# A change to a kernel

A Trainium2 kernel in Tile. Each change is traced through the code before it is run; then its result is given, and at the end why.

## The inputs

From the reference program:

~~~python
D_MODEL = 1024
BATCH = 1
SEQ = 2048
DEPTH = 1
POOL_WINDOWS = (2, 4, 8, 16)
N_POOL_GROUPS = len(POOL_WINDOWS)
POOL_WIDTH = D_MODEL // 2
POOL_GROUP = POOL_WIDTH // N_POOL_GROUPS
MLA_HEADS = 8
QK_NOPE = 64
QK_ROPE = 32
QK_DIM = QK_NOPE + QK_ROPE
V_HEAD = 64
MLA_WIDTH = MLA_HEADS * V_HEAD
Q_LORA = 256
KV_LORA = 128
ROPE_THETA = 10000.0
Q_BLOCK = 128
IN_WIDTH = POOL_WIDTH + Q_LORA + KV_LORA + QK_ROPE
MIX_WIDTH = POOL_WIDTH + MLA_WIDTH
N_EXPERTS = 64
TOP_K = 8
N_GROUPS = 8
TOPK_GROUPS = 4
D_EXPERT = 256
D_SHARED = 256
ROUTED_SCALE = 2.5
MOE_BLOCK = 128
ALPHA = (2 * DEPTH) ** 0.25
BETA = (8 * DEPTH) ** -0.25
LN_EPS = 1e-5
RMS_EPS = 1e-6
kernel_name = "hybrid_pool_mla_moe_deepnorm"
_drawn_inputs = setup_inputs
def setup_inputs(seed: int = 0) -> dict:
    key = jax.random.key(seed)
    ks = jax.random.split(key, 24)
    L = DEPTH
    def nrm(k, shape, scale):
        return jax.random.normal(k, shape, jnp.float32) * scale
    v_scale = jnp.concatenate([jnp.ones((QK_NOPE,), jnp.float32), jnp.full((V_HEAD,), BETA, jnp.float32)])
    w_kv_up = (nrm(ks[6], (L, KV_LORA, MLA_HEADS, QK_NOPE + V_HEAD), KV_LORA ** -0.5) * v_scale
               ).reshape(L, KV_LORA, MLA_HEADS * (QK_NOPE + V_HEAD))
    return {
        "x": nrm(ks[0], (BATCH, SEQ, D_MODEL), 1.0),
        "w_in": nrm(ks[1], (L, D_MODEL, IN_WIDTH), D_MODEL ** -0.5),
        "w_pool": nrm(ks[2], (L, N_POOL_GROUPS, POOL_GROUP, POOL_GROUP), POOL_GROUP ** -0.5),
        "pool_scale": 1.0 + nrm(ks[3], (L, POOL_WIDTH), 0.1),
        "q_norm_g": 1.0 + nrm(ks[4], (L, Q_LORA), 0.02),
        "w_q_up": nrm(ks[5], (L, Q_LORA, MLA_HEADS * QK_DIM), Q_LORA ** -0.5),
        "kv_norm_g": 1.0 + nrm(ks[7], (L, KV_LORA), 0.02),
        "w_kv_up": w_kv_up,
        "w_out": nrm(ks[8], (L, MIX_WIDTH, D_MODEL), MIX_WIDTH ** -0.5 * BETA),
        "ln1_g": 1.0 + nrm(ks[9], (L, D_MODEL), 0.02),
        "ln1_b": nrm(ks[10], (L, D_MODEL), 0.02),
        "w_router": nrm(ks[11], (L, D_MODEL, N_EXPERTS), D_MODEL ** -0.5),
        "router_bias": nrm(ks[12], (L, N_EXPERTS), 0.01),
        "w_gate": nrm(ks[13], (L, N_EXPERTS, D_MODEL, D_EXPERT), D_MODEL ** -0.5),
        "w_up": nrm(ks[14], (L, N_EXPERTS, D_MODEL, D_EXPERT), D_MODEL ** -0.5),
        "w_down": nrm(ks[15], (L, N_EXPERTS, D_EXPERT, D_MODEL), D_EXPERT ** -0.5 * BETA),
        "w_sh_gate": nrm(ks[16], (L, D_MODEL, D_SHARED), D_MODEL ** -0.5),
        "w_sh_up": nrm(ks[17], (L, D_MODEL, D_SHARED), D_MODEL ** -0.5),
        "w_sh_down": nrm(ks[18], (L, D_SHARED, D_MODEL), D_SHARED ** -0.5 * BETA),
        "ln2_g": 1.0 + nrm(ks[19], (L, D_MODEL), 0.02),
        "ln2_b": nrm(ks[20], (L, D_MODEL), 0.02),
    }
def setup_inputs(seed=0):
    import zlib
    import numpy as np
    out = dict(_drawn_inputs(seed))
    spreads = {}
    factors = {'q_norm_g': 8.0, 'kv_norm_g': 7.244, 'ln2_g': 2.842, 'ln2_b': 2.949}
    for name, (base, spread) in spreads.items():
        noise = np.random.default_rng([zlib.crc32(name.encode()), seed]).standard_normal(out[name].shape)
        drawn = base * np.exp(spread * noise) if base else spread * noise
        out[name] = __import__('jax').numpy.asarray(drawn.astype(out[name].dtype))
    for name, factor in factors.items():
        out[name] = (out[name] * factor).astype(out[name].dtype)
    return out
~~~

## The kernel

This version passes the check below. Parts that the changes do not touch are left out, as marked.

~~~python
import math
from contextlib import ExitStack
from itertools import chain, islice
import numpy as np
import concourse.bass as bass
import concourse.tile as tile
from concourse import masks, mybir
from concourse.bass import ds
from concourse._compat import with_exitstack
FT = mybir.dt.float32
FR = mybir.dt.float32r
BF = mybir.dt.bfloat16
HF = mybir.dt.float16
I32 = mybir.dt.int32
AF = mybir.ActivationFunctionType
OP = mybir.AluOpType
AX = mybir.AxisListType
PSUM = bass.MemoryType.PSUM
DRAM = bass.MemoryType.DRAM
D = 1024
S = 2048
NT = S // 128
NB = S // 512
POOLW = 512
LAT = 416
H = 8
QK_SCALE = 96 ** -0.5
E = 64
F = 256
ALPHA = 2 ** 0.25
LN_EPS = 1e-5
RMS_EPS = 1e-6
ROUTED_SCALE = 2.5
HX = D + E
CAPS = [376, 352, 336, 328, 320, 320] + [312] * 4 + [304] * 2 + [296] * 2 + [288] * 6 + [280] * 6 + [272] * 8 + [264] * 2
CAPS += [256] * (E - len(CAPS))
EARLY = [6, 7, 0]
LATE = [1, 2, 3, 4, 5]
ROUTES = [3, 7, 9, 11, 13, 14, 15]
def bcast_rows(ap, off, n, parts=128):
    return bass.AP(tensor=ap.tensor, offset=ap.offset + off, ap=[[0, parts], [1, n]])
class Layer:
    def __init__(self, ctx, tc, io):
        self.tc, self.nc, self.io, self.ctx = tc, tc.nc, io, ctx
        nc = tc.nc
        self.const = ctx.enter_context(tc.tile_pool(name="const", bufs=1))
        self.dram = ctx.enter_context(tc.tile_pool(name="dram", bufs=1, space=DRAM))
        self.psum = ctx.enter_context(tc.tile_pool(name="psum", bufs=1, space=PSUM))
        self.px = ctx.enter_context(ExitStack())
        self.open_px()
        d = self.dram
        self.qn = d.tile([2, 512, S], FT, name="qn")
        self.qr = d.tile([2, 256, S], FT, name="qr")
        self.kn = d.tile([2, 512, S], FT, name="kn")
        self.kr = d.tile([2, 32, S], FT, name="kr")
        self.vs = d.tile([S, H, 128], FT, name="vs")
        self.mixa = d.tile([2, POOLW, S], FT, name="mixa")
        self.mixb = d.tile([POOLW, S], FT, name="mixb")
        self.MX = {}
        self.hx = d.tile([S + 128, HX], FT, name="hx")
        self.acc = d.tile([S + 128, D], FT, name="acc")
        self.table = d.tile([E * S, 1], I32, name="table")
        self.ident = self.const.tile([128, 128], FT, name="ident")
        masks.make_identity(nc, self.ident)
    def ps2(self):
        return self.pxp.tile([128, 2, 512], FT, name="ps2", bufs=2)
    def psx(self):
        return self.pxp.tile([128, 512], FT, name="psx", bufs=2)
    def open_px(self):
# ... lines 70 to 78 stand in the diff
        self.nc.scalar.activation(hi, src, AF.Copy)
        (eng or self.nc.vector).tensor_tensor(lo, src, hi.bitcast(FT), op=OP.subtract)
    def split_scaled(self, hi, lo, src, scale):
        self.nc.scalar.activation(hi, src, AF.Copy, scale=scale)
        self.nc.vector.scalar_tensor_tensor(lo, src, scale, hi.bitcast(FT), op0=OP.mult, op1=OP.subtract)
    def mm3(self, out, lh, ll, rh, rl, first, last):
        mm = self.nc.tensor.matmul
        mm(out, lh, rh, start=first, stop=False)
        mm(out, lh, rl, start=False, stop=False)
        mm(out, ll, rh, start=False, stop=last)
    def project(self, attention):
        tc, nc, io = self.tc, self.nc, self.io
        with ExitStack() as ctx, ExitStack() as top:
            xs = ExitStack()
            stg = xs.enter_context(tc.tile_pool(name="p1s", bufs=2))
            x0 = xs.enter_context(tc.tile_pool(name="p1a", bufs=4))
            wp = ctx.enter_context(tc.tile_pool(name="p1w", bufs=1, side="right"))
            xp = ctx.enter_context(tc.tile_pool(name="p1x", bufs=1, side="right"))
            wi = top.enter_context(tc.tile_pool(name="p1i", bufs=1, side="right"))
            x = io["x"]
            xt, X, QK, U = {}, {}, {}, {}
            def load_x(i):
                xt[i] = x0.tile([128, D], FT, name="xt")
                nc.sync.dma_start(xt[i], x[0, i * 128:(i + 1) * 128, :])
            def transpose_x(b):
                xh, xl = X[b] = [], []
                for k in range(8):
                    pt = self.psx()
                    for i in range(4):
                        nc.tensor.transpose(pt[:, i * 128:(i + 1) * 128],
                                            xt[b * 4 + i][:, k * 128:(k + 1) * 128], self.ident)
                    t = xp.tile([128, 2, 512], FR, name="xT", bufs=9)
                    self.split(t[:, 0], t[:, 1], pt)
                    xh.append(t[:, 0])
                    xl.append(t[:, 1])
                    yield
            wih = wi.tile([128, 8, POOLW + LAT], FR, name="wih")
            wil = wi.tile([128, 8, POOLW + LAT], FR, name="wil")
            def load_win(k, c0, c1):
                s = stg.tile([128, 512], FT, name="wst")
                nc.sync.dma_start(s[:, :c1 - c0], io["w_in"][0, k * 128:(k + 1) * 128, c0:c1])
                self.split(wih[:, k, c0:c1], wil[:, k, c0:c1], s[:, :c1 - c0])
            def weight(name, src, cols):
                hl = [wp.tile([128, cols], FR, name=name + q) for q in "hl"]
                for c in range(0, cols, 512):
                    n = min(512, cols - c)
                    s = stg.tile([128, 512], FT, name="wst")
                    nc.sync.dma_start(s[:, :n], src[:, c:c + n])
                    self.split(hl[0][:, c:c + n], hl[1][:, c:c + n], s[:, :n])
                return hl
            for i in range(4):
                load_x(i)
            for k in range(8):
                load_win(k, POOLW, POOLW + LAT)
            for _ in transpose_x(0):
                pass
            for k in range(8):
                load_win(k, 0, POOLW)
            wq = [weight(f"wq{c}", io["wq"][c * 128:(c + 1) * 128, :], 768) for c in range(2)]
            wkv = weight("wkv", io["wkv"], 1024)
            wph = wp.tile([128, 4, 128], FR, name="wph")
            wpl = wp.tile([128, 4, 128], FR, name="wpl")
# ... lines 141 to 153 left out
            def staged():
                return xp.tile([128, 2, 520], FR, name="stg", bufs=4)
            def put(dst, t):
                nc.sync.dma_start(dst.rearrange("q r t -> r q t"), t.bitcast(FT))
            def latents(b):
                xh, xl = X[b]
# ... lines 160 to 170 left out
                junk = xp.tile([128, 512], FT, name="pl", bufs=1)
# ... lines 172 to 188 left out
                nc.vector.tensor_tensor(kro[:, :, 0:16], tmp[:, 0], tmp[:, 1], op=OP.subtract)
                nc.vector.tensor_tensor(kro[:, :, 16:32], tmp[:, 2], tmp[:, 3], op=OP.add)
                qk = QK[b] = []
                for c in (2, 0, 1):
                    pt = self.psx()
                    for j in range(4):
                        nc.tensor.transpose(pt[:, j * 128:(j + 1) * 128], lat[:, j, c * 128:(c + 1) * 128], self.ident)
                    t = xp.tile([128, 2, 512], FR, name=f"qn{c}", bufs=1)
                    self.split_scaled(t[:, 0], t[:, 1], pt, gcol[:, c:c + 1])
                    qk.append(t)
                pt = self.psx()
                for j in range(4):
                    nc.tensor.transpose(pt[0:32, j * 128:(j + 1) * 128], kro[:, j], self.ident)
                t = staged()
                self.split(t[0:32, 0, :512], t[0:32, 1, :512], pt[0:32])
                put(self.kr[:, :, b * 512:(b + 1) * 512], t[0:32, :, :512])
            def pool_in(b, g2):
                xh, xl = X[b]
# ... lines 207 to 228 left out
            def values(b):
                qk = QK[b]
                for j in range(4):
# ... lines 232 to 237 left out
                    nc.sync.dma_start(self.vs[b * 512 + j * 128:b * 512 + (j + 1) * 128], v.bitcast(FT))
                    yield
            def queries(b):
# ... lines 241 to 246 left out
                def out_tile():
                    return xp.tile([128, 2, 512], FR, name="xT", bufs=9) if b == NB - 1 else staged()
# ... lines 249 to 258 left out
                for gr in range(2):
# ... lines 260 to 269 left out
                    eng.tensor_tensor(t[:, 1, :512], ta, t[:, 0, :512].bitcast(FT), op=OP.subtract)
# ... lines 271 to 275 left out
            def pool_windows(b, g):
# ... lines 277 to 286 left out
                sm = src[:, 8 - w // 2:8 - w // 2 + n]
                with tc.high_priority(offset=0):
                    if t0 == 0:
                        nc.gpsimd.tensor_tensor(sm[:, :8], sm[:, :8], edge[:, 0, g], op=OP.mult)
                    if t0 + n == S:
                        nc.vector.tensor_tensor(sm[:, n - 8:], sm[:, n - 8:], edge[:, 1, g], op=OP.mult)
                    pl = xp.tile([128, 520], FT, name="pl", bufs=1)
                    nc.vector.scalar_tensor_tensor(pl[:, :n], sm, 1.0 / w, u[:, c0:c0 + n],
                                                   op0=OP.mult, op1=OP.subtract)
                    t = staged()
                    self.split(t[:, 0, :n], t[:, 1, :n], pl[:, :n])
# ... lines 298 to 316 left out
            def weave(main, *sides):
                for i, _ in enumerate(main):
# ... lines 319 to 322 left out
            for b in range(NB):
# ... lines 324 to 349 left out
                else:
# ... lines 351 to 360 left out
                    rest = islice(attention, 4)
                    weave(chain(side), (0, rest))
                    for _ in rest:
# ... lines 364 to 366 left out
                    means = [pool_windows(b, g) for g in range(2)]
                    for g in range(2):
                        pool_mix(b, g, means[g])
                    for _ in queries(b):
                        pass
                    for g in (3, 2):
                        pool_mix(b, g, pool_windows(b, g))
    def open_out(self):
        self.wp = self.ctx.enter_context(self.tc.tile_pool(name="w", bufs=8, side="right", reuse_waits="tile"))
        self.woh, self.wol = ([self.wp.tile([128, D], FR, name="w" + q) for _ in range(8)] for q in "hl")
        self.out_pool = ExitStack()
        self.outp = self.out_pool.enter_context(self.tc.tile_pool(name="wo", bufs=1, side="right", reuse_waits="tile"))
        self.wos = {}
    def load_out(self, k):
        self.wos[k] = self.outp.tile([128, D], FT, name="wos")
        self.nc.sync.dma_start(self.wos[k], self.io["w_out"][0, k * 128:(k + 1) * 128, :])
    def split_out(self, k, half):
        c = slice(half * 512, (half + 1) * 512)
        self.split(self.woh[k][:, c], self.wol[k][:, c], self.wos[k][:, c], self.nc.gpsimd)
    def attend(self):
        tc, nc, io = self.tc, self.nc, self.io
        with ExitStack() as ctx:
            self.base = self.ctx.enter_context(tc.tile_pool(name="base", bufs=1, reuse_waits="tile"))
            kp0 = ctx.enter_context(tc.tile_pool(name="p2s", bufs=1, reuse_waits="tile"))
            KK = [None, None]
            VV, Q, NM = [None, None], {}, {}
            ones = self.const.tile([128, 64], FT, name="ones")
            nc.vector.memset(ones, 1.0)
            def load_keys(h, parts=(0, 1)):
                i = h % 2
                fresh = h < 2
                if KK[i] is None:
                    pool, name = (kp, "kk") if i else (self.base, "big")
                    KK[i] = [pool.tile([128, 2, n], FR, name=f"{name}{n}") for n in (1536, 512)]
                for part in parts:
                    kk, c = KK[i][part], (slice(0, 1536), slice(1536, S))[part]
                    nc.sync.dma_start(kk[0:64].bitcast(FT),
                                      self.kn[:, h * 64:(h + 1) * 64, c].rearrange("q r t -> r q t"))
                    if fresh:
                        nc.sync.dma_start(kk[64:96].bitcast(FT), self.kr[:, :, c].rearrange("q r t -> r q t"))
                        n = c.stop - c.start
                        nc.gpsimd.tensor_copy(kk[96:97, 0], ones[96:97, 0:1].to_broadcast([1, n]))
            def key_columns(h, c0, n):
                kk, c = KK[h % 2][c0 >= 1536], c0 % 1536
                return kk[0:97, :, c:c + n]
            def load_values(h):
                if VV[h % 2] is None:
                    v = VV[h % 2] = kp.tile([128, NT, 132], FR, name=f"v{h % 2}")
                    nc.gpsimd.tensor_copy(v[:, :, 128:129], ones[:, 0:NT, None])
                nc.sync.dma_start(VV[h % 2][:, :, 0:128].bitcast(FT), self.vs[:, h].rearrange("(t p) e -> p t e", p=128))
            def load_q(h, b):
                if (h * NB + b) % 3:
                    q = kp.tile([128, 2, 512], FR, name="q", bufs=2)
                else:
                    q = self.base.tile([128, 2, 512], FR, name="small")
                t = slice(b * 512, (b + 1) * 512)
                nc.sync.dma_start(q[0:64].bitcast(FT), self.qn[:, h * 64:(h + 1) * 64, t].rearrange("q r t -> r q t"))
                for half in range(2):
                    r = (h // 4) * 128 + half * 64 + (h % 4) * 16
                    nc.sync.dma_start(q[64 + half * 16:80 + half * 16].bitcast(FT),
# ... lines 427 to 436 stand in the diff
            def maxima(h, b):
                if (h, b) not in NM:
                    NM[h, b] = kp0.tile([128, 4, 4], FT, name="m4", bufs=2)
                return NM[h, b]
            def max_red(h, b, i):
                qt, kb = divmod(i, 4)
                nc.vector.reduce_max(maxima(h, b)[:, qt, kb:kb + 1], MP.pop((h, b, i)), axis=AX.X)
            RN = []
            def rows(n):
                if not RN:
                    for name in ("rn0", "rn1"):
                        RN.append(kp.tile([128, 4, 97], FT, name=name))
                        nc.gpsimd.memset(RN[-1][:, :, 0:96], 0.0)
                return RN[n % 2]
            def max_neg(n):
                nm = rows(n)[:, :, 96] if n else kp0.tile([128, 4], FT, name="nm")
                nc.vector.tensor_reduce(nm, NM.pop(blocks[n]), axis=AX.X, op=OP.max, negate=True)
                return nm
            def max_row(n, pt):
                nc.scalar.activation(Q[blocks[n]][96:97, 0], pt, AF.Copy)
            def first_max():
                nm = max_neg(0)
                pt = self.psa()
                for qt in range(4):
                    nc.tensor.transpose(pt[0:32, qt * 128:(qt + 1) * 128], nm[:, qt:qt + 1].to_broadcast([128, 32]),
                                        self.ident)
# ... lines 463 to 469 stand in the diff
                if n + 2 < NBLK:
                    max_row(n + 2, pt[96:97])
                return pt
            ST, PT, ACC, AV, SM = {}, {}, {}, {}, {}
# ... lines 474 to 492 stand in the diff
                    a2 = wk.tile([128, 2, 512], FT, name="acc") if c == 1 else ACC[n]
                    eng.tensor_tensor(a2, ACC[n], p, op=OP.add)
                    ACC[n] = a2
                if c == 7:
# ... lines 497 to 509 stand in the diff
                pl = PT[n, c][1]
                for half in range(2):
                    t = 2 * c + half
                    nc.tensor.matmul(AV[n][1][0:65], VV[blocks[n][0] % 2][:, t, 64:129], pl[:, half],
                                     start=(t == 0), stop=(t == NT - 1))
            def values_high(n, c):
                ph = PT.pop((n, c))[0]
                for half in range(2):
                    t = 2 * c + half
                    nc.tensor.matmul(AV[n][0], VV[blocks[n][0] % 2][:, t, 0:128], ph[:, half],
# ... lines 520 to 534 stand in the diff
            def invert(n):
                rec = wk.tile([128, 4], FT, name="rec")
                nc.vector.reciprocal(rec, SM.pop(n)[:, 0:8].rearrange("p (t r) -> p t r", t=4)[:, :, 0])
                return lambda: nc.scalar.activation(rows(n)[:, :, 0:64], rec[:, :, None].to_broadcast([128, 4, 64]),
                                                    AF.Copy)
            def evac_low(n):
                o = wk.tile([65, 512], FT, name="o", bufs=2)
                nc.vector.tensor_tensor(o, AV[n][1][0:65], bot, op=OP.add)
                AV[n] = AV[n][0], o
                eng = nc.gpsimd if n + 1 < NBLK else nc.vector
                eng.tensor_tensor(ACC[n][64:65], ACC[n][64:65], o[64:65], op=OP.add)
            def evac_high(n):
                hi, o = AV[n]
                nc.vector.tensor_tensor(o[0:64], hi[0:64], o[0:64], op=OP.add)
                AV[n] = o
            def finish(n, pt):
                h, b = blocks[n]
                o = AV.pop(n)[0:64]
                nc.vector.tensor_tensor(o, o, pt[0:64], op=OP.mult)
                nc.sync.dma_start(self.mixb[h * 64:(h + 1) * 64, b * 512:(b + 1) * 512], o)
            blocks = [(h, b) for h in range(H) for b in range(NB)]
            NBLK = len(blocks)
            LEAD = 8 + 5
            done = 8
            load_keys(0, (0,))
            load_q(0, 0)
            yield
            for part in range(2):
                if part:
                    load_keys(0, (1,))
                    yield
                for i in range(16):
                    if i % 4 // 3 == part:
                        max_mm(*blocks[0], i)
                        max_red(*blocks[0], i)
                        yield
            first_max()
            kp = ctx.enter_context(tc.tile_pool(name="p2k", bufs=1, reuse_waits="tile"))
            load_values(0)
            load_q(0, 1)
            yield
            self.prepare_constants()
            self.open_out()
            wk = ctx.enter_context(tc.tile_pool(name="p2w", bufs=1, reuse_waits="tile"))
            bot = wk.tile([65, 512], FT, name="bot")
            nc.gpsimd.memset(bot[64:65], 0.0)
            rest = []
            self.open_px_attention()
            ctx.enter_context(tc.manual_schedule())
            for s in range(8 * NBLK + 8):
                n, c = divmod(s, 8)
                live = n < NBLK
                ahead = n + 1 < NBLK
                if live and c == 0:
                    if n % NB == 0 and n // NB + 1 < H:
                        load_keys(n // NB + 1)
                    if n + 2 < NBLK:
                        load_q(*blocks[n + 2])
                if c == 2 and n % NB == 0 and n // NB + 1 < H:
# ... lines 594 to 639 stand in the diff
                    self.load_mix(0, 0)
                if live and c == 0 and n == NBLK - 2:
                    self.load_mix(0, 1)
                if live and c == 5 and n == NBLK - 2:
                    self.split_mix(0)
                if live and 8 <= n < 24 and c == 3:
                    self.split_out(*divmod(n - 8, 2))
                if ahead and c == 5:
                    max_neg(n + 1)
                if n and c == 4:
                    sums(n - 1)
                if c == 6:
                    turned = turn(n - 1)
        self.px.close()
        self.open_px()
    def load_mix(self, u, part):
        t = slice(u * 256, (u + 1) * 256)
        if part == 0:
            pool, name = (self.mixp, "mix") if u % 2 else (self.base, "big")
            a = pool.tile([128, 3, 4, 256], FR, name=name + "1536", bufs=1)
            b = pool.tile([128, 4, 256], FR, name=name + "512", bufs=1)
            self.MX[u] = [a[:, 0], a[:, 1], a[:, 2], b]
            for q in range(2):
                self.nc.sync.dma_start(self.MX[u][q].bitcast(FT),
                                       self.mixa[q, :, t].rearrange("(k p) t -> p k t", p=128))
        else:
            self.nc.sync.dma_start(self.MX[u][3].bitcast(FT), self.mixb[:, t].rearrange("(k p) t -> p k t", p=128))
    def split_mix(self, u):
        m = self.MX[u]
        self.split(m[2], m[3], m[3].bitcast(FT))
    def fill_tables(self, pool):
        nc = self.nc
        z = pool.tile([128, 512], FT, name="wst")
        nc.gpsimd.memset(z, 0.0)
        for dst, n in ((self.hx, HX), (self.acc, D)):
            for c in range(0, n, 512):
                m = min(512, n - c)
                nc.sync.dma_start(dst[S:, c:c + m], z[:, :m])
        rows = self.table.rearrange("(e q r) o -> q e (r o)", q=4, r=512)
        for q in range(0, 4, 2):
            pad = pool.tile([128, 512], I32, name="wst")
            for i in range(2):
                nc.gpsimd.iota(pad[i * 64:(i + 1) * 64], pattern=[[1, 32], [0, 16]], base=S + (q + i) * 32,
                               channel_multiplier=0)
                nc.sync.dma_start(rows[q + i], pad[i * 64:(i + 1) * 64])
    def prepare_constants(self):
        nc, c = self.nc, self.const
        self.rt = self.ctx.enter_context(self.tc.tile_pool(name="rt", bufs=1, side="right", reuse_waits="tile"))
        self.iota_f = c.tile([128, 128], FT, name="iota_f")
        nc.gpsimd.iota(self.iota_f, pattern=[[1, 128]], base=0, channel_multiplier=0,
                       allow_small_or_imprecise_dtypes=True)
        self.iota_p = c.tile([128, 1], FT, name="iota_p")
        nc.gpsimd.iota(self.iota_p, pattern=[[0, 1]], base=0, channel_multiplier=1,
                       allow_small_or_imprecise_dtypes=True)
        self.before = c.tile([128, 128], FT, name="before")
        nc.vector.tensor_scalar(self.before, self.iota_f, self.iota_p, None, op0=OP.is_gt)
        self.mhalf = c.tile([128, 2], FT, name="mhalf")
        nc.gpsimd.memset(self.mhalf, -0.5)
        self.zeros = c.tile([128, 2, 32], FT, name="zeros")
        nc.gpsimd.memset(self.zeros, 0.0)
# ... lines 700 to 706 left out
    def rsqrt(self, pool, v, n, name):
# ... lines 708 to 711 left out
        half = pool.tile([128, n], FT, name=name + "h", bufs=2)
        nc.vector.tensor_scalar(i, v.bitcast(I32), 1, None, op0=OP.logical_shift_right)
        nc.vector.tensor_scalar(half, v, -0.5, None, op0=OP.mult)
        nc.vector.tensor_scalar(y.bitcast(I32), i, -1.0, float(0x5F3759DF), op0=OP.mult, op1=OP.add)
        for _ in range(3):
            if n == 1:
                nc.vector.scalar_tensor_tensor(t, y, half, y, op0=OP.mult, op1=OP.mult)
            else:
                nc.vector.tensor_tensor(t, y, y, op=OP.mult)
                nc.vector.tensor_tensor(t, t, half, op=OP.mult)
# ... lines 722 to 727 left out
    def mix_and_route(self):
        tc, nc, io = self.tc, self.nc, self.io
        with ExitStack() as ctx:
            rt, woh, wol = self.rt, self.woh, self.wol
            self.st = self.ctx.enter_context(tc.tile_pool(name="st", bufs=3, reuse_waits="tile"))
            self.hp = self.ctx.enter_context(tc.tile_pool(name="hp", bufs=1, reuse_waits="tile"))
            xp = self.mixp = ctx.enter_context(tc.tile_pool(name="p3x", bufs=1, reuse_waits="tile"))
# ... lines 735 to 746 left out
            wr = self.outp.tile([128, 8, 128], FR, name="wos")
# ... lines 748 to 767 left out
            def tile_out(i):
                u, j = divmod(i, 2)
                c = slice(j * 128, (j + 1) * 128)
                xt = XT.pop(i)
# ... lines 772 to 782 left out
                st = xp.tile([128, 4], FT, name="st", bufs=2)
# ... lines 784 to 793 left out
                if u in LATE:
                    nc.scalar.activation(xt, h, AF.Copy, scale=ALPHA)
                    nc.sync.dma_start(self.acc[i * 128:(i + 1) * 128], xt)
                b, j4 = divmod(i, 4)
                if j4 == 0:
                    HT[b] = self.hp.tile([128, 2, 8, 512], FR, name="ht")
                for k4 in range(2):
                    pt = self.psx()
                    for k in range(4):
                        kk = 4 * k4 + k
                        nc.tensor.transpose(pt[:, k * 128:(k + 1) * 128], h[:, kk * 128:(kk + 1) * 128], self.ident)
                    o = [HT[b][:, q, 4 * k4:4 * k4 + 4, j4 * 128:(j4 + 1) * 128] for q in range(2)]
                    self.split(o[0], o[1], pt.rearrange("p (k t) -> p k t", k=4))
# ... lines 807 to 809 left out
            def route(b, j0, j1):
# ... lines 811 to 814 left out
                pl = self.psa()
                for k in range(8):
                    nc.tensor.matmul(pl[:, :w.stop - w.start], wr[:, k], hh[:, k, w], start=(k == 0), stop=False)
                    nc.tensor.matmul(pl[:, :w.stop - w.start], wr[:, k], hl[:, k, w], start=False, stop=(k == 7))
                lt = xp.tile([128, 512], FT, name="lt")
                nc.scalar.activation(lt[:, :n * 128], pl[:, o:o + n * 128], AF.Copy)
                pt = self.psa()
                for j in range(n):
                    nc.tensor.transpose(pt[:, j * 128:(j + 1) * 128], lt[:, j * 128:(j + 1) * 128], self.ident)
                l2 = xp.tile([128, 4, 2, E], FT, name="l2")
                l2 = l2[:, :n]
                nc.scalar.activation(l2, pt[:, :n * 128].rearrange("p (j a e) -> p j a e", j=n, a=2), AF.Copy)
# ... lines 827 to 857 left out
                nc.vector.reduce_sum(rk, e1, axis=AX.X)
# ... lines 859 to 872 left out
                sm = t3("sm", 4)
                nc.vector.reduce_sum(sm, ws, axis=AX.X)
                nc.vector.reciprocal(sm, sm)
                for j in range(n):
                    nc.vector.tensor_scalar(ws[:, j], ws[:, j], sm[:, j:j + 1], ROUTED_SCALE, op0=OP.mult, op1=OP.mult)
# ... lines 878 to 900 left out
                for j in range(n):
                    for k in range(8):
                        st = nc.gpsimd.indirect_dma_start(
                            out=self.table, out_offset=bass.IndirectOffsetOnAxis(ap=ri[:, j, k:k + 1], axis=0),
# ... lines 905 to 907 left out
                        scat.append(st)
# ... lines 909 to 930 left out
    def rank_experts(self, wp, run, capt):
# ... lines 932 to 941 left out
        low = t("low", [64, 64])
        nc.vector.tensor_scalar(low, self.iota_f[0:64, 0:64], self.iota_p[0:64], None, op0=OP.is_lt)
        nc.vector.scalar_tensor_tensor(scr, nrow, ncol, low, op0=OP.is_equal, op1=OP.mult)
# ... lines 945 to 960 left out
        nc.vector.tensor_tensor(c2[:, 0:1], c2[:, 0:1], ft, op=OP.subtract)
# ... lines 962 to 971 left out
        nc.vector.tensor_tensor(fp, ft, P, op=OP.subtract)
# ... lines 973 to 976 left out
        for i, c in enumerate((self.iota_p[0:64], fp, cap)):
# ... lines 978 to 995 left out
    def split_unit(self, job, u, pair=None, eng=None):
        shape = [128, D] if u[0] == "d" else [128, 8, 128]
        h_, l_ = pair or [self.wp.tile(shape, FR, name="w" + q) for q in "hl"]
        self.split(h_, l_, job.staged.pop(u), eng)
        job.U[u] = h_, l_
    def gate_up(self, job, f):
        n = job.n
        xh, xl = job.xT
        ps = self.ps2()
        for a, name in enumerate("gu"):
# ... lines 1006 to 1008 left out
        job.ps[f] = ps
    def experts(self):
        tc, nc, io = self.tc, self.nc, self.io
        with ExitStack() as ctx:
            gp, tp, xp = (ctx.enter_context(tc.tile_pool(name="p4" + q, bufs=2, reuse_waits="tile")) for q in "gtx")
# ... lines 1014 to 1019 left out
            for i, job in enumerate(jobs[2:late + 1]):
                job.side = i % 2
            both = []
            def late_columns(j):
                if not both:
                    both.append(self.hp.tile([128, 2, 2, 8, 256], FR, name="ht"))
                jobs[j].xT = [both[0][:, j % 2, q] for q in range(2)]
            def load(j):
                job = jobs[j]
                if job.rank is None:
                    for i in range(2):
# ... lines 1031 to 1033 left out
                        job.xs.append(x)
# ... lines 1035 to 1043 left out
            def load_weights(j):
                job = jobs[j]
                if job.rank is not None:
# ... lines 1047 to 1052 left out
            def weigh(job, t):
                def evac(y, ps, w, m):
                    nc.scalar.activation(y[0:m, w], ps, AF.Copy, scale=job.wc[t][0:m])
# ... lines 1056 to 1062 left out
            def add(b, t):
                if t == 0:
                    HS[b] = xp.tile([128, 2, 2], FT, name="hs", bufs=3)
                def evac(y, ps, w, m):
                    i = w.start // 512
                    nc.vector.scalar_tensor_tensor(y[:, w], ps, 1.0, y[:, w], op0=OP.mult, op1=OP.add,
                                                   accum_out=HS[b][:, t, i:i + 1])
                return evac
            A, HS, first_y = {}, {}, []
            def down(j, t, m):
                job = jobs[j]
                a = A.get(job.shared)
                if j > late:
                    ex.down(job, t, m, add(job.shared, t), a[:, t])
                elif j == late:
                    first_y.append(ex.down(job, t, m, copy))
                elif job.rank is None:
# ... lines 1080 to 1094 left out
            def pace_down():
                while behind:
                    behind.pop()()
            def step(j, n=0):
# ... lines 1099 to 1130 left out
                if j > late:
                    behind.append(lambda: [(down(j, t, m), pace(n)) for t, m in enumerate(job.rows)])
                    return
                for t, m in enumerate(job.rows):
# ... lines 1135 to 1161 left out
            def finish(b):
                a, s = A[b], {}
                def sums():
                    st = s["st"] = xp.tile([128, 3, 2], FT, name="sq", bufs=2)
                    if b in HS:
                        nc.vector.tensor_tensor(st[:, 0], HS[b][:, :, 0], HS[b][:, :, 1], op=OP.add)
                    else:
                        for t in range(2):
                            nc.scalar.activation(junk, a[:, t], AF.Copy, accum_out=st[:, 0, t:t + 1])
                    nc.vector.tensor_scalar(st[:, 0], st[:, 0], -1.0 / D, None, op0=OP.mult)
                    for t in range(2):
                        nc.scalar.activation(junk, a[:, t], AF.Square, bias=st[:, 0, t:t + 1],
                                             accum_out=st[:, 1, t:t + 1])
                def scales():
                    st = s["st"]
                    nc.vector.tensor_scalar(st[:, 2], st[:, 1], 1.0 / D, LN_EPS, op0=OP.mult, op1=OP.add)
                    s["rstd"] = self.rsqrt(xp, st[:, 2], 2, "ln")
                def norm(t):
                    x, m, rstd = a[:, t], s["st"][:, 0, t:t + 1], s["rstd"][:, t:t + 1]
                    if t == 0:
                        nc.vector.scalar_tensor_tensor(x, x, m, g2, op0=OP.add, op1=OP.mult)
                    else:
                        nc.vector.tensor_tensor(m, m, rstd, op=OP.mult)
                        nc.scalar.activation(x, x, AF.Identity, bias=m, scale=rstd)
                def out(t):
                    x, rstd = a[:, t], s["rstd"][:, t:t + 1]
                    if t == 0:
                        nc.vector.scalar_tensor_tensor(x, x, rstd, b2, op0=OP.mult, op1=OP.add)
                    else:
                        nc.gpsimd.tensor_tensor(x, x, g2, op=OP.mult)
                        nc.gpsimd.tensor_tensor(x, x, b2, op=OP.add)
                    r = b * 256 + t * 128
                    nc.sync.dma_start(io["out"][0, r:r + 128, :], a[:, t])
                return [sums, lambda: (scales(), norm(0), norm(1)), lambda: out(0), lambda: out(1)]
            for b in LATE[:2] + EARLY:
                fetch(b)
            for t, y in enumerate(first_y):
                a = A[LATE[0]][:, t]
                nc.gpsimd.tensor_tensor(a, a, y, op=OP.add)
            work += finish(LATE[0])
            early = list(EARLY)
            for k in range(1, len(LATE)):
# ... lines 1204 to 1206 left out
                for _ in range(2 if k == 1 else min(1, len(early))):
                    work += finish(early.pop(0))
                step(j, -(-len(work) // 6))
                if k + 1 < len(LATE):
                    behind.append(lambda b=LATE[k], f=behind.pop(): (f(), work.extend(finish(b))))
# ... lines 1212 to 1230 left out
    def beyond(self, ex, tab, more):
        tc, nc, io = self.tc, self.nc, self.io
        with tc.For_i(0, more, 1) as j:
# ... lines 1234 to 1245 left out
            pairs = [[self.wp.tile([128, D], FR, name="w" + q) for q in "hl"] for _ in range(2)]
# ... lines 1247 to 1251 left out
            for f, pair in enumerate(pairs):
                self.split_unit(job, ("d", f), pair)
            def evac(y, ps, w, m):
                nc.scalar.activation(y[0:m, w], ps, AF.Copy, scale=job.wc[0][0:m])
# ... lines 1256 to 1261 left out
        self.xs, self.wc, self.U, self.staged, self.h, self.ps = [], [], {}, {}, {}, {}
        self.xT = None
        self.side = 0
class Experts:
# ... lines 1266 to 1277 left out
    def gather(self, job, idx, ecol):
        nc = self.nc
        job.idx, job.ecol = idx, ecol
        for t, m in enumerate(job.rows):
            x = self.x_tile()
            nc.gpsimd.indirect_dma_start(out=x[0:m], out_offset=None, in_=self.L.hx,
                                         in_offset=bass.IndirectOffsetOnAxis(ap=idx[0:m, t:t + 1], axis=0))
            job.xs.append(x)
    def weights_of(self, job, keep=None):
        nc = self.nc
        if job.rank is None:
            return
        for t, m in enumerate(job.rows):
# ... lines 1291 to 1294 left out
            if keep is not None:
                nc.vector.tensor_tensor(w[0:m], w[0:m], keep[0:m], op=OP.mult)
            job.wc.append(w)
    def columns(self, job, t):
        nc, L = self.nc, self.L
        if job.xT is None:
            pool, name = (self.L.hp, "ht") if job.side else (self.tp, "xT")
            x = pool.tile([128, 2, 8, self.CAP], FR, name=name, bufs=1)
            job.xT = x[:, 0], x[:, 1]
        m, x = job.rows[t], job.xs[t]
        for k4 in range(2):
            pt = L.psx()
            for k in range(4):
                kk = 4 * k4 + k
                nc.tensor.transpose(pt[:, k * m:(k + 1) * m], x[0:m, kk * 128:(kk + 1) * 128], L.ident[0:m, 0:m])
            o = [q[:, 4 * k4:4 * k4 + 4, t * 128:t * 128 + m] for q in job.xT]
            L.split(o[0], o[1], pt[:, 0:4 * m].rearrange("p (k t) -> p k t", k=4))
    def act(self, job, f):
        nc, n, xp = self.nc, job.n, self.xp
        if f == 0:
            job.h = [self.L.base.tile([128, 2 * self.CAP], FR, name=name) for name in ("big512", "small")]
# ... lines 1316 to 1328 left out
    def down(self, job, t, m, evac, y=None, spare=False):
        mm = self.nc.tensor.matmul
        c = slice(t * 128, t * 128 + m)
        if y is None:
            y = self.y_tile()
        ps = [self.L.psx() if spare else self.L.psa(), self.L.psa()]
# ... lines 1335 to 1346 left out
    def down_narrow(self, job, t, m):
        nc, gs, t0 = self.nc, job.gs, self.TAIL
        y = self.y_tile()
        for hf in range(2):
            w = slice(hf * 512, (hf + 1) * 512)
            ps = self.L.psx() if hf else self.L.psa()
# ... lines 1353 to 1360 left out
    def scatter(self, job, t, y, m):
        self.nc.gpsimd.indirect_dma_start(
            out=self.L.acc, out_offset=bass.IndirectOffsetOnAxis(ap=job.idx[0:m, t:t + 1], axis=0),
            in_=y[0:m], in_offset=None, compute_op=OP.add)
def constants():
# ... lines 1366 to 1374 left out
    for g in range(4):
        w = 2 << g
        for a, ts in enumerate((range(8), range(S - 8, S))):
            for i, t in enumerate(ts):
# ... lines 1379 to 1381 left out
def arrange(inputs):
    a = {k: np.ascontiguousarray(np.asarray(v)) for k, v in inputs.items()}
    wq = a.pop("w_q_up")[0].reshape(256, H, 96)
    nope = wq[:, :, :64].reshape(256, 512)
    rope = wq[:, :, 64:].reshape(256, 2, 4, 2, 16).transpose(0, 1, 3, 2, 4).reshape(256, 256)
    a["wq"] = np.ascontiguousarray(np.concatenate([nope, rope], axis=1))
    wkv = a.pop("w_kv_up")[0].reshape(128, H, 128)
    a["wkv"] = np.ascontiguousarray(np.concatenate([wkv[:, :, :64].reshape(128, 512), wkv[:, :, 64:].reshape(128, 512)], axis=1))
# ... lines 1390 to 1419 left out
~~~

## The check

Each version is built for the chip and then run in the instruction-level simulator with its race detector on. The run must end, and the outputs must be finite and agree with the reference within bounds. A version can fail by a data race, a semaphore race, a deadlock, NaN or inf, wrong values, a read of memory that it has not written, or a refusal by the build. The simulator fills memory that was never written with NaN and refuses most reads of bytes that still belong to an earlier tile. Tile gives a tile its slot at its first write; tiles of one tag take their slots in the order in which the code first writes them, while other ready work may be reordered; a deadlock over slots is found when the kernel is built.

## Change 1, to the kernel above

~~~diff
--- before.py
+++ after.py
@@ -70,9 +70,7 @@
         self.pxp = self.px.enter_context(self.tc.tile_pool(name="psx", bufs=1, space=PSUM))
     def open_px_attention(self):
         self.px.close()
-        pool = self.px.enter_context(self.tc.tile_pool(name="pxx", bufs=1, space=PSUM))
-        self.pss = pool.tile([128, 4, 512], FT, name="ps")
-        self.pxx = pool.tile([128, 2, 512], FT, name="pxx")
+        self.pxp = self.px.enter_context(self.tc.tile_pool(name="pxx", bufs=1, space=PSUM))
     def psa(self):
         return self.psum.tile([128, 512], FT, name="psa", bufs=2)
     def split(self, hi, lo, src, eng=None):
@@ -427,10 +425,9 @@
                                       self.qr[:, r:r + 16, t].rearrange("q r t -> r q t"))
                 Q[h, b] = q
             MP = {}
-            def max_mm(h, b, i, ps=None):
+            def max_mm(h, b, i):
                 qt, kb = divmod(i, 4)
-                if ps is None:
-                    ps = self.psx()
+                ps = self.psx()
                 nc.tensor.matmul(ps, Q[h, b][0:96, 0, qt * 128:(qt + 1) * 128],
                                  key_columns(h, kb * 512, 512)[0:96, 0], start=True, stop=True)
                 MP[h, b, i] = ps
@@ -463,7 +460,7 @@
                 max_row(0, pt[0:1])
             def turn(n):
                 rn = rows(n)
-                pt = self.pxx[:, 1]
+                pt = self.pxp.tile([128, 512], FT, name="psm")
                 m = 97 if n + 2 < NBLK else 64
                 for qt in range(4):
                     nc.tensor.transpose(pt[0:m, qt * 128:(qt + 1) * 128], rn[:, qt, 0:m], self.ident)
@@ -474,19 +471,19 @@
             def scores(n, c, half):
                 h, b = blocks[n]
                 k, q = key_columns(h, (2 * c + half) * 128, 128), Q[h, b]
-                st = ST[n, c] = self.pss[:, 2 * (c % 2):2 * (c % 2) + 2]
-                nc.tensor.matmul(st[:, half], k[:, 0], q[0:97, 0], start=True, stop=False)
-                nc.tensor.matmul(st[:, half], k[0:96, 0], q[0:96, 1], start=False, stop=False)
-                nc.tensor.matmul(st[:, half], k[0:96, 1], q[0:96, 0], start=False, stop=True)
-            def exps(n, c):
+                st = ST[n, c, half] = self.pxp.tile([128, 512], FT, name="ps", bufs=3)
+                nc.tensor.matmul(st, k[:, 0], q[0:97, 0], start=True, stop=False)
+                nc.tensor.matmul(st, k[0:96, 0], q[0:96, 1], start=False, stop=False)
+                nc.tensor.matmul(st, k[0:96, 1], q[0:96, 0], start=False, stop=True)
+            def exps(n, c, half):
+                if half == 0:
+                    PT[n, c] = wk.tile([128, 2, 512], FR, name="ph", bufs=5), wk.tile([128, 2, 512], FR, name="pl", bufs=4)
+                st, ph = ST[n, c, half], PT[n, c][0]
+                nc.scalar.activation(ph[:, half], st, AF.Exp, scale=QK_SCALE)
+                nc.scalar.activation(st, st, AF.Exp, scale=QK_SCALE)
+            def add(n, c):
                 eng = nc.gpsimd if n + 1 < NBLK else nc.vector
-                st = ST[n, c]
-                ph = wk.tile([128, 2, 512], FR, name="ph", bufs=6)
-                nc.scalar.activation(ph, st, AF.Exp, scale=QK_SCALE)
-                for half in range(2):
-                    nc.scalar.activation(st[:, half], st[:, half], AF.Exp, scale=QK_SCALE)
-                PT[n, c] = ph
-                p = ph.bitcast(FT)
+                p = PT[n, c][0].bitcast(FT)
                 if c == 0:
                     ACC[n] = p
                 else:
@@ -497,13 +494,9 @@
                     af = wk.tile([128, 512], FT, name="af")
                     eng.tensor_tensor(af, ACC[n][:, 0], ACC[n][:, 1], op=OP.add)
                     ACC[n] = af
-            def low(n, c):
-                ph = PT[n, c]
-                pl = wk.tile([128, 2, 512], FR, name="pl", bufs=4)
-                st = ST.pop((n, c))
-                for half in range(2):
-                    nc.vector.tensor_tensor(pl[:, half], st[:, half], ph[:, half].bitcast(FT), op=OP.subtract)
-                PT[n, c] = ph, pl
+            def low(n, c, half):
+                ph, pl = PT[n, c]
+                nc.vector.tensor_tensor(pl[:, half], ST.pop((n, c, half)), ph[:, half].bitcast(FT), op=OP.subtract)
             def values_low(n, c):
                 if c == 0:
                     AV[n] = self.psa(), self.psa()
@@ -520,15 +513,16 @@
                                      start=(t == 0), stop=(t == NT - 1))
             def max_pair(h, b, i):
                 qt, kp = divmod(i, 2)
+                ps = MP[h, b, i] = self.pxp.tile([128, 2, 512], FT, name="pxx")
                 for j in range(2):
-                    nc.tensor.matmul(self.pxx[:, j], Q[h, b][0:96, 0, qt * 128:(qt + 1) * 128],
+                    nc.tensor.matmul(ps[:, j], Q[h, b][0:96, 0, qt * 128:(qt + 1) * 128],
                                      key_columns(h, (2 * kp + j) * 512, 512)[0:96, 0], start=True, stop=True)
             def max_pair_red(h, b, i):
                 qt, kp = divmod(i, 2)
-                nc.vector.reduce_max(maxima(h, b)[:, qt, 2 * kp:2 * kp + 2], self.pxx, axis=AX.X)
+                nc.vector.reduce_max(maxima(h, b)[:, qt, 2 * kp:2 * kp + 2], MP.pop((h, b, i)), axis=AX.X)
             def sums(n):
                 acc = ACC.pop(n)
-                sm = SM[n] = self.pxx[:, 1]
+                sm = SM[n] = self.pxp.tile([128, 512], FT, name="psm")
                 for qt in range(4):
                     nc.tensor.matmul(sm[:, 2 * qt:2 * qt + 2], acc[:, qt * 128:(qt + 1) * 128], ones[:, 0:2],
                                      start=True, stop=True)
@@ -594,46 +588,42 @@
                     load_values(n // NB + 1)
                 mx = [blocks[i // 8] + (i % 8,) for i in range(done, min(done + 2, LEAD + s, 8 * NBLK))]
                 done += len(mx)
-                narrow = n and c in (4, 6)
-                if live:
-                    scores(n, c, 0)
-                if narrow:
-                    for h, b, i in mx[0:1]:
-                        max_mm(h, b, 2 * i, self.pxx[:, 0])
-                if live:
-                    scores(n, c, 1)
-                for f in rest:
-                    f()
-                rest = []
-                if live:
-                    exps(n, c)
-                if n and c == 5:
-                    rest.append(invert(n - 1))
-                if s and (s - 1) // 8 < NBLK:
-                    low(*divmod(s - 1, 8))
+                vs = [divmod(s - i, 8) for i in {2: (), 3: (3, 2)}.get(c, (2,)) if s >= i and (s - i) // 8 < NBLK]
                 if n and c == 2:
                     evac_low(n - 1)
                 if n and c == 3:
                     evac_high(n - 1)
-                if n and c == 7:
-                    finish(n - 1, turned)
-                for j, (h, b, i) in enumerate(mx):
-                    if narrow and j == 0:
-                        max_red(h, b, 2 * i)
-                    else:
-                        max_pair(h, b, i)
-                        max_pair_red(h, b, i)
-                vs = [divmod(s - i, 8) for i in {2: (), 3: (3, 2)}.get(c, (2,)) if s >= i and (s - i) // 8 < NBLK]
+                if live:
+                    scores(n, c, 0)
+                for f in rest:
+                    f()
+                rest = []
+                for m in mx:
+                    max_pair(*m)
+                    if m is not mx[-1]:
+                        max_pair_red(*m)
+                if live:
+                    exps(n, c, 0)
                 for v in vs:
                     values_low(*v)
-                if narrow:
-                    for h, b, i in mx[0:1]:
-                        max_mm(h, b, 2 * i + 1, self.pxx[:, 0])
-                        max_red(h, b, 2 * i + 1)
+                if live:
+                    scores(n, c, 1)
+                    exps(n, c, 1)
+                    add(n, c)
+                if s and (s - 1) // 8 < NBLK:
+                    low(*divmod(s - 1, 8), 1)
+                for m in mx[-1:]:
+                    max_pair_red(*m)
+                if live:
+                    low(n, c, 0)
                 for v in vs:
                     values_high(*v)
                 if n and c == 1:
                     rest.append(lambda hi=AV[n - 1][0]: nc.scalar.activation(bot[0:64], hi[64:128], AF.Copy))
+                if n and c == 5:
+                    rest.append(invert(n - 1))
+                if n and c == 7:
+                    finish(n - 1, turned)
                 if live and 7 <= n < 23 and n % 2 and c == 5:
                     self.load_out((n - 7) // 2)
                 if live and c == 0 and n == NBLK - 3:
~~~

### Trace

1. Hunks in order.
 - `open_px_attention`: the `ps` tile (4 banks) and the persistent `pxx` tile (2 banks) go. `self.pxp` becomes the pool "pxx".
 - `max_mm`: the `ps` argument goes. It always takes `self.psx()`.
 - `turn`: `pt` is a tile of tag `psm`.
 - `scores`/`exps`/`add`: one-bank tiles of tag `ps`, bufs=3, per half. `ph` goes from 6 to 5 buffers and `pl` stays at 4. The sum moves to `add`.
 - `low`: works per half.
 - `max_pair`/`max_pair_red`: tag `pxx`, handed over through `MP`.
 - `sums`: tag `psm`.
 - Main loop: `vs` is computed early, `evac_low` and `evac_high` stand ahead of `scores(n, c, 0)` and ahead of `for f in rest`, and the narrow path is gone. Values, lows and reductions are re-interleaved. The appends to `rest` and the call of `finish` stand at the end of the trip.

2. PSUM space. `psa` has 2 banks, `ps` 3, `pxx` 2 and `psm` 1. That makes 8 of the 8 banks the Trainium skill's PSUM page gives per partition. `psx` is used by `max_mm` only for block 0, before `open_px_attention()`, so its pool is still the old one. This fits exactly.

3. Can the `ps` ring of three deadlock? At s=0 the tiles (0,0,0) and (0,0,1) are written, and `low(n, c, 0)` frees the first. At s=1, (0,1,0) is the second live tile and (0,1,1) the third. Then `low(*divmod(s - 1, 8), 1)` frees (0,0,1), and `low(n, c, 0)` frees (0,1,0). A middle trip repeats that. At s=8*NBLK nothing new is taken and the last half is released. At most three are live, and no writer needs a slot whose reader stands later.

4. `pxx`, one slot. At s=0, `mx` holds i=8 and 9: pair 8, reduction 8, pair 9, then reduction 9 after the low. `m is not mx[-1]` compares distinct tuple objects, so each key is popped once. At s=2 `done` is min(14, 15)=14, at s=3 it is 16, and afterwards one more per step. At s=8n+5 `done` is 8n+18, while `max_neg(n + 1)` needs 8n+16. The maxima are complete in time. `m4` holds blocks n+1 and n+2 between 8n+4 and 8n+5, within its two buffers.

5. `psm`, one slot. `sums(n - 1)` at c=4 writes it, and `invert(n - 1)` at c=5 reads it by `reciprocal`. `turn(n - 1)` at c=6 takes it next, and `max_row` and `finish` at c=7 read it. The next `sums` is at c=4 of the following block. `rest` with the inverse copy runs at c=6 ahead of `turn`, so `rows(n-1)[:, :, 0:64]` is ready.

6. `ph` with 5 and `pl` with 4. Values lag by two steps. c=2 has none, and c=3 has s-3 and s-2. At c=3 `exps(n, c, 0)` writes a fourth live `ph` before the values free two. `add` at c=1 reads `ph` of c=0 while `values_high` of it comes at c=3. `pl` gets its slot at `low(n, c, 0)`, after `values_low`, so at most three are live. `values_low` of s-2 follows `low(..., 1)` of s-2, which ran at step s-1. Both halves are written.

7. Engine legality: `exps` reads and writes a single fp32 bank on ScalarE, and `low` takes one PSUM input and one SBUF input on VectorE. The PSUM page allows at most one PSUM tensor input for VectorE. `add` on GpSimd touches only SBUF. All legal.

8. The accumulator banks. `values_low(n, 0)` runs at c=3 and takes two `psa` tiles. `evac_low(n-1)` stands at c=2 and `evac_high(n-1)` at the start of c=3, so both old tiles have had their last reader traced. The values load at c=2 of a new head follows the last values of block n-1 (c=7), taken at c=1. No slot problem here.

9. Does `evac_low` still find `bot`? Its read is `nc.vector.tensor_tensor(o, AV[n][1][0:65], bot, op=OP.add)`, all 65 partitions. The writers are `nc.gpsimd.memset(bot[64:65], 0.0)` before the loop, and the lambda `nc.scalar.activation(bot[0:64], hi[64:128], AF.Copy)`. By hand:
 - s=0..8: the condition `n and c == 1` never holds, so partitions 0..63 of `bot` have no writer.
 - s=9 (n=1, c=1): `for f in rest` runs an empty list. `values_high(0, 7)` completes the sum. The lambda is appended at the trip's end.
 - s=10 (n=1, c=2): `evac_low(0)` is issued first and reads `bot[0:65]`. Only afterwards come `scores(1, 2, 0)` and `for f in rest: f()`, the first write of `bot[0:64]`.
 
 In the version before, `for f in rest` stood above `evac_low`, so the copy came first.

10. Could ordering by the framework rescue it? Dependences follow the order in which the code issues accesses. The later copy is a write after read, so it is made to wait for `evac_low(0)`. Manual schedule does not move the copy ahead either. No other printed line writes `bot[0:64]`.

11. What does the read meet? `bot` has its slot through the memset of partition 64, but bytes of partitions 0..63 have no write under this tile. The pool `p2w` opens after projection work whose large tiles (`wih` and `wil` at 29,696 bytes each per partition, nine `xT` of 4,096) filled much of SBUF. The bytes may be an earlier tile's, or never written. Either way it is a read of unwritten memory of this tile. If it were let through, NaN or stale data would reach `o`, then `mixb`. Exact pool addresses cannot be formed from the printed lines.

12. Later blocks: at s=18, `evac_low(1)` would read block 0's upper half in `bot`, and so on up to the last block. Those are wrong sums even if the first read passed, but they come later.

13. Weighing. PSUM slots, `ph`/`pl` rings, maxima and `psm` order all close. The certain fault, on every schedule, is `evac_low(0)` at s=10 reading `bot[0:64]` ahead of its only writer. It is met before any output is compared. The forecast is a refused read of memory that was not written or still is another tile's. NaN is the runner-up if those bytes are fresh and the read is allowed, and stale values in later blocks come after that.

Verdict before the run: it reads memory that it has not written, or goes out of bounds (chance of passing: 3 in 100).

### Result

The version read memory that it had not written, or went out of bounds.

~~~text
RuntimeError: Attempt to read data for sbuf tensor bot_2686 (id: 358) accessed memory that's potentially conflicting with
  - wil_97 (line 114, id: 8)
~~~

## Trying a fix

Step 9 found this fault. The message's `bot_2686` (id 358) is its `bot`, read in `evac_low(0)`; `wil_97` (line 114, id 8) is the projection weight tile whose bytes still lie there. The queued copies in `rest` must again be issued ahead of the evacuations.

~~~diff
--- before.py
+++ after.py
@@ -590,4 +590,7 @@
                 done += len(mx)
                 vs = [divmod(s - i, 8) for i in {2: (), 3: (3, 2)}.get(c, (2,)) if s >= i and (s - i) // 8 < NBLK]
+                for f in rest:
+                    f()
+                rest = []
                 if n and c == 2:
                     evac_low(n - 1)
@@ -596,7 +599,4 @@
                 if live:
                     scores(n, c, 0)
-                for f in rest:
-                    f()
-                rest = []
                 for m in mx:
                     max_pair(*m)
~~~

The copy queued at c=1 follows `values_high` of the block's last chunk and now precedes `evac_low` at c=2, so all 65 partitions of `bot` are written for every block. Both evacuations still precede the `psa` writes at c=3. At c=6 the inverse copy still precedes `turn`. No tile or buffer is added. The remaining risk is a later fault that the early stop hid, in a ring or a left-out line; the recounted rings close, so a pass is likely. Chance of passing: 88 in 100.

The patched version passed the check.

The run confirms that issuing the queued copy ahead of `evac_low` removes the refused read and that the rings close; the patched version was not run on a chip. The patch cures the fault and gives up the evacuation's place ahead of the copies; it also issues the copies ahead of `scores(n, c, 0)`, which the fault did not need. The cause's "ahead of the evacuations" is too wide: `evac_high` never reads `bot`. Moving the `evac_low` block below the `rest` loop would also mend it.

## Why change 1 failed

A dependency follows the order in which the code issues the accesses: that is the framework's rule. A copy issued after a read is a write after that read, so the read does not wait for the copy. In the kernel before change 1 the `rest` loop stood above `evac_low`, and that order protected the read.

A chip would be harmed too, by the code's own order: block 0 would add leftover bytes, and each later block would add the previous block's upper half.

The trace in hindsight. The forecast before the change's run was right, and steps 9 and 10 decided it. Step 5 has one false statement: "`max_row` and `finish` at c=7 read it". `max_row` is called inside `turn`, so it reads at c=6, and only `finish` reads at c=7. The one `psm` slot still closes. Step 4 also misplaces reduction 9 at s=0 "after the low": the call `low(*divmod(s - 1, 8), 1)` is skipped at s=0, and `low(n, c, 0)` stands after the reduction. The one `pxx` slot still closes, because each pair is reduced before the next pair is written.

The result settles step 11's doubt: the bytes were an earlier tile's. Step 12's stale halves from s=18 on are absent from the patched version, because the same move places each copy first. The recounted 8 banks, 29,696 bytes and 8n+18 hold.

To carry over. When a change moves a read relative to a list of deferred closures, find the step in which each closure runs and check that it is issued before every read that needs what it writes, starting with the first block.
